# A change to a kernel

A Trainium2 kernel in raw Bass. Each change is traced through the code before it is run; then its result is given, and at the end why.

## The inputs

From the reference program:

~~~python
D_MODEL = 1024
BATCH = 1
SEQ = 256
DEPTH = 1
SB_HEADS = 8
SB_HEAD_DIM = 64
MLA_HEADS = 8
QK_NOPE_DIM = 64
QK_ROPE_DIM = 32
V_HEAD_DIM = 64
Q_LORA_RANK = 256
KV_LORA_RANK = 128
SB_WIDTH = SB_HEADS * SB_HEAD_DIM
MLA_WIDTH = MLA_HEADS * V_HEAD_DIM
D_MIX = SB_WIDTH + MLA_WIDTH
IN_COLS = 3 * SB_WIDTH + Q_LORA_RANK + KV_LORA_RANK + QK_ROPE_DIM
D_FF = 2816
CONV_WIDTH = 3
PLE_DIM = 256
Q_BLOCK = 128
ROPE_THETA = 10000.0
NORM_EPS = 1e-6
MAX_POS_OFFSET = 4096
CHUNK = 64
D_MIX_2 = D_MODEL
C_CONV = D_MIX_2 // 4
CONV_WIDTH_2 = 31
N_HEADS = 8
HEAD_DIM = 64
D_ATT = N_HEADS * HEAD_DIM
D_Q_LAT = 256
D_KV_LAT = 128
IDX_HEADS = 8
IDX_DIM = 64
TOPK_MAX = 256
C_POOL = D_MIX_2 // 4
POOL_WINDOWS = (2, 4, 8, 16)
POOL_GROUP = C_POOL // 4
N_GROUPS = 4
EXPERTS_PER_GROUP = 8
N_EXPERTS = N_GROUPS * EXPERTS_PER_GROUP
D_EXPERT = 512
MOE_BLOCK = 128
EPS = 1e-6
IN_SPLITS = (C_CONV, C_CONV, D_Q_LAT, D_KV_LAT, IDX_HEADS * IDX_DIM, IDX_DIM, IDX_HEADS, C_POOL)
def setup_inputs(seed=0):
    out = dict(first_inputs(seed))
    for name, value in second_inputs(seed + 1).items():
        if name != "x":
            out[name + "_2"] = value
    return out
def setup_inputs(seed=0):
    import zlib
    import numpy as np
    out = dict(_drawn_inputs(seed))
    spreads = {}
    factors = {'conv_b': 6.183,
     'g_ple_gate': 5.526,
     'b_ple_gate': 8.0,
     'norm1_g_2': 8.0,
     'conv_b_2': 52.749,
     'conv_ln_g_2': 8.0,
     'conv_ln_b_2': 50.986,
     'q_norm_g_2': 8.0,
     'kv_norm_g_2': 8.0,
     'w_uq_2': 3.159,
     'w_uk_2': 3.061,
     'pool_scale_2': 5.623,
     'norm2_g_2': 5.33,
     'router_g_b_2': 8.0,
     'router_e_b_2': 8.0}
    for name, (base, spread) in spreads.items():
        noise = np.random.default_rng([zlib.crc32(name.encode()), seed]).standard_normal(out[name].shape)
        drawn = base * np.exp(spread * noise) if base else spread * noise
        out[name] = __import__('jax').numpy.asarray(drawn.astype(out[name].dtype))
    for name, factor in factors.items():
        out[name] = (out[name] * factor).astype(out[name].dtype)
    return out
~~~

## The kernel

This version passes the check below. Parts that the changes do not touch are left out, as marked.

~~~python
import math
import itertools
import concourse.bass as bass
from concourse import mybir
from contextlib import ExitStack
import numpy as np
F32 = mybir.dt.float32
F32R = mybir.dt.float32r
I32 = mybir.dt.int32
ALU = mybir.AluOpType
ACT = mybir.ActivationFunctionType
AX = mybir.AxisListType
S = 256
# ... lines 14 to 59 left out
    def then_inc(self, signal, *key):
        signal.value += signal.step
        signal.at[key[0] if len(key) == 1 else key] = signal.value
        if self.ins is not None:
            self.ins.then_inc(signal.sem, signal.step)
        return (signal.sem, signal.value)
class Program:
# ... lines 67 to 69 left out
    def wait_ge(self, *marks):
        for mark in marks:
            if mark is None:
                continue
            sem, value = mark
            if value > self.passed.get(id(sem), 0):
                self.passed[id(sem)] = value
                if self.e is not None:
                    self.e.wait_ge(sem, value)
    def matmul(self, o, l, r, start, stop):
        return Issue(self.e and self.e.matmul(o, l, r, start=start, stop=stop, skip_group_check=True))
# ... lines 81 to 84 left out
    def copy(self, o, i, scale=1.0):
        return Issue(self.e and self.e.activation(o, i, ACT.Copy, scale=scale))
# ... lines 87 to 90 left out
    def tensor_tensor(self, o, a, b, op):
        return Issue(self.e and self.e.tensor_tensor(o, a, b, op))
# ... lines 93 to 106 left out
    def reduce(self, o, i, op):
        return Issue(self.e and self.e.tensor_reduce(o, i, AX.X, op))
# ... lines 109 to 113 left out
def build(nc, A, out):
    with ExitStack() as ctx:
# ... lines 116 to 129 left out
        yT = sb("yT", [128, 2048])
        with nc.sbuf_tensor("fr", [128, 17408], F32R) as fr:
            pass
        ar = sb("ar", [128, 17408])
# ... lines 134 to 138 left out
        misc = sb("misc", [128, 304])
        ps = ctx.enter_context(nc.psum_tensor("ps", [128, 8, 512], F32))
# ... lines 141 to 147 left out
        pe_mod, act_mod, dve_mod, pool_mod = signals("mod")
        pe_soft, act_soft, dve_soft, pool_soft = signals("soft")
# ... lines 150 to 154 left out
        pe_in2, act_in2, dve_in2, pool_in2 = signals("in2")
        pe_conv, act_conv, dve_conv, pool_conv = signals("conv")
        pe_out2, act_out2, dve_out2, pool_out2 = signals("out2")
# ... lines 158 to 171 left out
        def loaded(name, j, half=0):
            return ring_in[PLACE[name, j]][name, j, half]
        def col(name, k=0, n=1):
            o = COL[name][0] + k
            return cols[:, o:o + n]
# ... lines 177 to 179 left out
        def tile(buf, k, o=0):
            return buf[:, o + k * S:o + (k + 1) * S]
        def bank(b, lo=0, hi=512):
            return ps[:, b, lo:hi]
        def half(b, m):
            return ps[:, b, m * S:m * S + S]
        def wide(ap, n):
            return ap.rearrange("p (o t) -> p o t", o=1).broadcast_to([128, n, ap.shape[1]])
        def by(ap, n):
            return ap.rearrange("p (n t) -> p n t", t=n)
# ... lines 190 to 195 left out
        ident, ntri, ones = cn("ident"), cn("ntri"), cn("ones")
# ... lines 197 to 208 left out
        cmv = by(cm, 128)[:, 0:3:2, :]
        rcol, silu_c, mod, small = misc[:, 4:6], misc[:, 8:16], misc[:, 256:304], misc[:, 16:48]
# ... lines 211 to 230 left out
        partial, fac, mt, dg = misc[:, 56:60], misc[:, 72:78], yT, rb[:, 0, :]
# ... lines 232 to 234 left out
        def conv_place(j, part_):
            o = 1024 * (j % 2) + 512 * part_
            return yT[:, o:o + 512]
# ... lines 238 to 247 left out
        up, cacc, ctmp, qi, kiT, wiT = 0, 576, 1088, 1600, 2624, 2880
        cqn, ckvn, qu, qabs, vd, score = 3136, 3648, 3904, 4928, 6976, 8000
        rel, work, madd, p2, p4, p8, p16 = 8384, 9920, 10304, 10688, 11232, 11776, 12048
        pu, pmx, sA2, wT2, rwo, pwo = 12320, 12864, 13376, 14912, 16448, 16736
        UQ, UK, UV, RW = 0, 1024, 2048, 2560
        ut = misc[:, 128:256]
        upad = ar[:, up:up + 572].rearrange("p (c t) -> p c t", t=286)
        sig = ar[:, ctmp:ctmp + 512]
        acc = [ar[:, cacc + S * c:cacc + S * c + S] for c in range(2)]
        ki, wit, wi = ar[:, kiT:kiT + S], ar[64:72, wiT:wiT + S], misc[:, 80:96]
        sc, wk, ma = ar[:, score:score + 384], ar[:, work:work + 384], ar[:, madd:madd + 384]
        far = ar[0:64, score:score + 384].rearrange("p (c t) -> p c t", t=64)[:, 1:6:4, :]
        m8 = misc[:, 96:112]
        SPANS = ((0, 128, 0), (128, 384, 1))
        puv = ar[:, pu:pu + 544].rearrange("p (c t) -> p c t", t=272)
        mu, cvec = rb[:, 0, :], ar[:, cacc:cacc + 512]
        rw, pw = ar[:, rwo:rwo + 288], ar[:, pwo:pwo + 256]
        rw3 = rw.rearrange("p (k n) -> p k n", n=36)
# ... lines 266 to 272 stand in the diff
        sums = ar[:, 768:1024]
        TOKB = (2, 3, 4, 5)
        YB = (4, 5, 6, 7)
        def pview(o, c):
            return ar[:, o:o + 272 * c].rearrange("p (c t) -> p c t", t=272)
# ... lines 278 to 287 left out
        low, mxc = misc[:, 16:48], misc[:, 80:81]
        assert taken[0] <= 512
        rk = 1
        def bc(m, n):
            return m.broadcast_to([128, 2, n])
        def four(ap):
            return ap.rearrange("p j (g e) -> p j g e", e=8)
        def over_eight(ap):
            return ap.rearrange("p j (g o) -> p j g o", o=1).broadcast_to([128, 2, 4, 8])
        def fours(ap):
            return ap.rearrange("p (e o) -> p e o", o=1).broadcast_to([128, 4, 32])
# ... lines 299 to 309 left out
        part8, whole = misc[:, 16:32], misc[:, 32:38]
# ... lines 311 to 324 left out
        def expert_in(j):
            if j in more:
                return landed[f"again{j}" if j > 11 else f"more{j}"]["all"]
            return loaded("exps", j, int(j in (12, 13)))
# ... lines 329 to 334 left out
        def tensor(pe):
# ... lines 336 to 342 left out
            def turned_over(b, r):
                for j in range(2):
                    t = pe.matmul(bank(b, 128 * j, 128 * j + 128), r[:, j:j + 1].broadcast_to([128, 128]), ident, True, True)
                return t
# ... lines 347 to 437 left out
            for k in range(8):
# ... lines 439 to 452 left out
                if k == 3:
                    pe.wait_ge(act_lat["sq", 0])
                    for n in range(2):
                        t = pe.matmul(half(4, 0), ones, tile(sq, n), n == 0, n == 1)
                    t.then_inc(pe_lat, "norm", 0)
                    pe.wait_ge(act_lat["sq", 1])
                    pe.matmul(half(5, 0), ones, tile(sq, 0, 1024), True, True).then_inc(pe_lat, "norm", 1)
            stick_scores(2, act_stick["w", 0])
            stick_scores(3, act_stick["w", 1])
            for i in range(2):
                pe.wait_ge(pool_stick["w", i], act_lat["v", 1])
                weighted(i, pair(wT, i), vS, 6).then_inc(pe_stick, "values", i)
            for i in range(4):
                b = (4, 5, OB[1], OB[0])[i]
                pe.wait_ge(loaded("wqkv", 0), *((act_lat["root", 0], act_lat["root", 1]), (), (act_lat["v", 0],), (act_stick["o", 0],))[i])
# ... lines 468 to 485 left out
            for i in range(2, 4):
                pe.wait_ge(pool_stick["w", i], dve_lat["qm", 2])
                weighted(i, pair(wT, i), vS, 7).then_inc(pe_stick, "values", i)
# ... lines 489 to 491 left out
                    pe.matmul(ps[:, b + par, 0:128], ar[rows, q(par):q(par) + 128], ar[rows, k(par):k(par) + 128], True, True)
                    t = pe.matmul(ps[:, b + par, 128:384], ar[rows, q(par) + 128:q(par) + 256], ar[rows, k(par):k(par) + 256], True, True)
                t.then_inc(pe_soft, kind, "scores", i)
            def mla_scores(i):
                pe.wait_ge(act_lat["qm", 3], dve_lat["qm", 3], act_lat["km", 3], pool_lat["kr"],
# ... lines 497 to 503 stand in the diff
                pe.wait_ge(dve_soft[kind, "shares", i])
                for par in range(2):
                    for n, lo in ((0, 0), (1, 128), (2, 256)):
                        x = sbuf[:, par * 384 + lo:par * 384 + lo + 128]
                        t = pe.transpose(ps[:, b + par, n * 128:n * 128 + 128], x, ident)
                t.then_inc(pe_soft, kind, "turn", i)
            def values(kind, i, pbuf, v, *ready):
                pe.wait_ge(act_soft[kind, "turned", i], *ready)
                weighted(i, pbuf, v, OB[i // 2]).then_inc(pe_soft, kind, "values", i)
            mla_s, mla_p = (yT[:, 0:768], yT[:, 768:1536]), (ar[:, pA:pA + 768], sq[:, 1280:2048])
# ... lines 514 to 525 left out
            pe.matmul(half(7, 1), ones, sd[:, 0, :], True, True).then_inc(pe_wo, "total", 0)
            mla_scores(3)
            values("mla", 0, mla_p[0], vm, dve_lat["vm", 1], dve_lat["qm", 3])
            values("mla", 1, mla_p[1], vm)
# ... lines 530 to 533 left out
            values("mla", 2, mla_p[0], vm, act_wo["root", 0])
            mod_slot(6)
            values("mla", 3, mla_p[1], vm)
# ... lines 537 to 546 left out
            pe.wait_ge(act_soft["mla", "turned", 3])
            for n in range(2):
                for j in range(2):
                    out_products(j, n, range(4))
                    if (j, n) == (0, 0):
                        pe.wait_ge(dve_mod["mod", 0])
                        column_sums(5, [(tile(sq, k), act_wo["osq", k // 2]) for k in range(4)]).then_inc(pe_wo, "sums", 1)
                        pe.wait_ge(act_wo["sums", 1])
                        pe.matmul(half(5, 1), ones, sd[:, 1, :], True, True).then_inc(pe_wo, "total", 1)
# ... lines 556 to 616 left out
            def embed(j, n, *free):
                pe.wait_ge(loaded("wple", 0), landed["p"]["all"], *free)
# ... lines 619 to 652 left out
            turned_over(3, misc[:, 126:128]).then_inc(pe_joint, "ple", "over")
            mod_slot(11)
            pe.wait_ge(loaded("win2", 0), dve_gate["z", 0, 1], dve_gate["z", 1, 1])
            for k in range(8):
                pe.wait_ge(act_in2["h", k])
                for m in range(4):
                    t = pe.matmul(half(m // 2, m % 2), slot("win2", 0)[:, 512 * k + 128 * m:512 * k + 128 * m + 128], tile(hT, k),
                                  k == 0 and m % 2 == 0, k == 7)
            t.then_inc(pe_in2, "glu")
            mod_total(2, act_gate["e", 0, 1])
            def projected(o, j, step, lo, n=128):
                for k in range(8):
                    t = pe.matmul(o, slot("win2", j)[:, step * k + lo:step * k + lo + n], tile(hT, k), k == 0, k == 7)
                return t
            for j in range(2):
# ... lines 668 to 682 stand in the diff
                    t = pe.matmul(ps[:, b + par, 128:384], ar[rows, m + 128:m + 256], ki[rows, 0:256], True, True)
                t.then_inc(pe_in2, "scores", i)
            def column_root_sums(b, n, at):
                for j in range(2):
                    for k in range(n):
                        o = at + k * S + 128 * j
                        t = pe.matmul(ps[:, b, j:j + 1], sq[:, o:o + 128], ones[:, 0:1], j == 0 and k == 0, k == n - 1)
                return t
            for j in range(2):
                t = projected(half(4, j), 2, 512, 128 + 128 * j)
            t.then_inc(pe_conv, "cq")
            projected(half(6, 0), 2, 512, 384).then_inc(pe_conv, "ckv")
            for j in range(2):
                pe.wait_ge(loaded("win2", 3))
                t = projected(half(7, j), 3, 256, 128 * j)
                if j == 0:
                    pe.wait_ge(act_conv["sq", 0], act_in2["wi"])
                    column_root_sums(5, 2, 0).then_inc(pe_conv, "norm", 0)
                    pe.wait_ge(act_conv["sq", 1], act_in2["relu", 2])
                    column_root_sums(0, 1, 512).then_inc(pe_conv, "norm", 1)
            t.then_inc(pe_conv, "pool")
            pe.wait_ge(dve_conv["r", 0], act_conv["root", 0])
# ... lines 705 to 713 stand in the diff
                pe.wait_ge(loaded("wsm2", 0), act_conv["ckv"])
                for n in range(2):
                    for k in range(2):
                        pe.wait_ge(dve_conv["cq", k])
                        o = UQ + k * 512 + 256 * j + 128 * n
# ... lines 719 to 725 stand in the diff
                for par in range(2):
                    h = 2 * i + par
                    t = pe.matmul(half(b, par), slot("wsm2", 0)[:, UK + 128 * h:UK + 128 * h + 128], tile(ar, i, qu), True, True)
                    t.then_inc(pe_conv, "qa", i, par)
            for j in range(2):
                pe.wait_ge(act_conv["qa", j], dve_conv["ckv"])
# ... lines 732 to 738 stand in the diff
                              tile(yT, kk), b not in started, last)
                started.add(b)
                return t
            def mix_parts(i, ks):
                for n in range(2):
                    for k in ks:
                        mix_product(half(4 + i, n), 4 + i, i, k, n, False)
# ... lines 746 to 773 stand in the diff
            pe.wait_ge(loaded("wout2", 1))
            for kk in (0, 1, 6, 7, 2, 3):
                mix_product(bank(6, 0, S), 6, 2, kk, 0, False)
            def wout2_tile(k, ks):
                b, o = place[k]
                for kk in ks:
                    t = mix_product(bank(b, o, o + S), b, k // 2, kk, k % 2, kk == ks[-1])
                t.then_inc(pe_out2, "tile", k)
            def tile_logits(k):
                pe.wait_ge(dve_out2["x", k])
# ... lines 784 to 786 left out
                t.then_inc(pe_out2, "logits", k)
            pe.wait_ge(act_out2["at", 1])
            for k in range(4):
                wout2_tile(k, (4, 5))
            pe.wait_ge(pool_conv["rwg"])
# ... lines 792 to 812 left out
            pe.wait_ge(dve_out2["squares"])
            for j in range(2):
                t = pe.matmul(ps[:, ST, S + j:S + j + 1], sums[:, 128 * j:128 * j + 128], ones[:, 0:1], True, True)
# ... lines 816 to 820 left out
            pe.wait_ge(dve_route["M"], act_route["root"])
            pe.matmul(ps[:, rk, 0:64], ut, M.rearrange("p j n -> p (j n)"), True, False)
            pe.matmul(ps[:, rk, 32:64], ones, M[:, 0, :], False, True).then_inc(pe_route, "rank")
            def gather(g, n):
                b = 2 + n
                pe.wait_ge(dve_exp["chosen", g, 1], dve_exp["y", g - 1 if n or g == 1 else g - 2, n], act_exp["row", 1, 0] if g == 4 and n == 0 else None)
                for c in range(4):
                    k = 4 * n + c
                    for j in range(2):
                        t = pe.matmul(ps[:, b, 128 * c:128 * c + 128], yT[:, 1024 * j + 128 * k:1024 * j + 128 * k + 128],
# ... lines 831 to 934 left out
        def scalar(act):
            def row_root(o, i, dim):
                return act.activation(o, i, ACT.Sqrt, bias=eps, scale=1.0 / dim)
# ... lines 938 to 1033 left out
            def turned(kind, i, p):
# ... lines 1035 to 1146 left out
            for i, (f, n) in enumerate(DOWN_ORDER):
# ... lines 1148 to 1151 left out
                if (f, n) == (8, 1):
                    act.activation(misc[:, 2:3], eps, ACT.Sqrt).then_inc(act_down, "tables")
# ... lines 1154 to 1163 left out
            def gate_rounded(n, k):
                src, hi, _ = gate_part(n, k)
                act.wait_ge(loaded("wgate", n), pe_gate[1, 0, k] if n else pe_down[21, 1, 1])
                act.copy(hi, src).then_inc(act_gate, "hi", n, k)
            def gate_input(k):
                act.wait_ge(dve_joint["ffn", "x", k])
                act.copy(tile(fr, k, GX[0]), tile(xT, k), col("g_ple_gate", k)).then_inc(act_gate, "x_hi", k)
# ... lines 1171 to 1190 left out
            for n in range(2):
                for j in range(2):
# ... lines 1193 to 1196 left out
                    if n and j:
                        act.activation(misc[:, 2:3], eps, ACT.Sqrt).then_inc(act_gate, "tables")
# ... lines 1199 to 1204 left out
            for k in range(8):
                act.wait_ge(dve_in2["h", k])
                act.activation(tile(hT, k), tile(hT, k), ACT.Identity, bias=mod[:, k:k + 1]).then_inc(act_in2, "h", k)
            act.wait_ge(pe_in2["glu"])
            act.activation(sig, bank(1), ACT.Sigmoid).then_inc(act_in2, "gate")
# ... lines 1210 to 1219 stand in the diff
                act.wait_ge(pe_in2["scores", i], dve_in2["weighed", i - 2] if i > 1 else None)
                act.activation(as2(ar[:, rel + 768 * (i % 2):rel + 768 * (i % 2) + 768]), two(2 * (i % 2)), ACT.Relu).then_inc(act_in2, "relu", i)
            act.wait_ge(pe_conv["cq"])
            t = act.copy(yT[:, 0:512], bank(4)).then_inc(act_conv, "cq")
            act.wait_ge(t)
            act.activation(sq[:, 0:512], yT[:, 0:512], ACT.Square).then_inc(act_conv, "sq", 0)
            act.wait_ge(pe_conv["ckv"])
            t = act.copy(yT[:, 512:768], half(6, 0)).then_inc(act_conv, "ckv")
            act.wait_ge(t)
            act.activation(sq[:, 512:768], yT[:, 512:768], ACT.Square).then_inc(act_conv, "sq", 1)
            for i, (b, dim, c) in enumerate(((5, 256, 116), (0, 128, 120))):
                act.wait_ge(pe_conv["norm", i])
                row_root(misc[:, c:c + 2], ps[:, b, 0:2], dim).then_inc(act_conv, "root", i)
# ... lines 1233 to 1246 stand in the diff
            for j in range(2):
                act.wait_ge(pe_conv["vd", j])
                act.copy(ar[:, vd + 512 * j:vd + 512 * j + 512], bank((7, 5)[j])).then_inc(act_conv, "vd", j)
            act.wait_ge(dve_conv["dn"], dve_conv["cq", 1])
            for c in range(2):
                act.activation(tile(yT, c), acc[c], ACT.Silu, scale=col("ln_g", c), bias=col("ln_b", c)).then_inc(act_conv, "mix", c)
            dsa_s, dsa_p = ([pair(o, i) for i in range(2)] for o in (sA2, wT2))
            def dsa_out(p):
                act.wait_ge(pe_soft["dsa", "values", 2 * p + 1], dve_conv["ckv"])
                act.copy(yT[:, 512 + 512 * p:1024 + 512 * p], bank(OB[p])).then_inc(act_out2, "at", p)
# ... lines 1257 to 1263 stand in the diff
            shares("dsa", 2, dsa_s[0], 0.125)
            dsa_out(0)
            shares("dsa", 3, dsa_s[1], 0.125)
            turned("dsa", 2, dsa_p[0])
            turned("dsa", 3, dsa_p[1])
            dsa_out(1)
            act.tables("sqrt_and_others")
            for k in range(8):
                act.wait_ge(dve_out2["x", k], pool_out2["squares", k - 4] if k > 4 else None)
                act.activation(tile(sq, k % 4) if k else sums, tile(xT, k), ACT.Square).then_inc(act_out2, "xsq", k)
            act.wait_ge(pe_route["cols"])
            row_root(misc[:, 112:114], ps[:, ST, S:S + 2], 1024).then_inc(act_route, "root")
            act.wait_ge(dve_route["rh"], pe_out2["logits", 7])
            for n in (0, 2, 1, 3):
                act.wait_ge(pe_route["tokens", n])
                act.copy(yT[:, 512 * n:512 * n + 512], bank(TOKB[n]), misc[:, 114 + n // 2:115 + n // 2]).then_inc(act_route, "h", n)
# ... lines 1280 to 1283 left out
            def modulated(g, k, x):
                o = sq[:, 1024 * (g % 2) + 128 * k:1024 * (g % 2) + 128 * k + 128]
                act.activation(o, x, ACT.Identity, scale=gc[:, k:k + 1], bias=sh[:, k:k + 1]).then_inc(act_exp, "x", g, k)
# ... lines 1287 to 1294 left out
            act.wait_ge(dve_conv["gc"])
# ... lines 1296 to 1310 left out
            for i in range(5):
                lo, n = (256 * i, 256) if i < 3 else (768 + 128 * (i - 3), 128)
                for j in range(2):
                    act.wait_ge(pe_end["sum", j, i])
# ... lines 1315 to 1317 left out
            row_root(whole[:, 2:4], whole[:, 0:2], 1024).then_inc(act_end, "root")
# ... lines 1319 to 1322 left out
        def vector(dve):
# ... lines 1324 to 1452 left out
                dve.tensor_copy(ar[:, modp:modp + 512], bank(4 if s else 5)).then_inc(dve_mod, "sum", s)
            def mod_total(s):
                turned = ps[:, 5, 0:16].rearrange("p (c q) -> p q c", q=4)
                o, mb = (x.rearrange("p (q c) -> p q c", c=4) for x in (mod[:, 16 * s:16 * s + 16], col("mod_b", 16 * s, 16)))
                dve.wait_ge(pe_mod["total", s])
                dve.tensor_tensor(o, turned, mb, ALU.add).then_inc(dve_mod, "mod", s)
# ... lines 1459 to 1606 left out
            dve.wait_ge(pool_conv["ut"])
            dve.scalar_tensor_tensor(ut, ident, -1000.0, ut, ALU.mult, ALU.add).then_inc(dve_conv, "ut")
            t = dve.scalar_tensor_tensor(gc1, mod[:, 8:16], 1.0, col("norm1_g", 0, 8), ALU.add, ALU.mult).then_inc(dve_in2, "gain")
            dve.wait_ge(t, pe_joint["ple", "over"])
            for k in range(8):
                dve.scalar_tensor_tensor(tile(hT, k), tile(xT, k), gc1[:, k:k + 1], half(3, 0), ALU.mult, ALU.mult).then_inc(dve_in2, "h", k)
            mod_sum(2)
            mod_total(2)
            dve.wait_ge(act_in2["gate"], pool_conv["pad"])
            t = dve.tensor_tensor(upad[:, :, 30:286], by(bank(0), S), by(sig, S), ALU.mult).then_inc(dve_in2, "glu")
            dve.wait_ge(t)
            for c in range(2):
                dve.tensor_scalar(acc[c], upad[:, c, 0:S], col("conv_k2", 31 * c), col("conv_b2", c), ALU.mult, ALU.add).then_inc(
                    dve_conv, "tap", 0, c)
            for k in range(1, 31):
                for c in range(2):
                    dve.wait_ge(dve_conv["tap", k - 1, c])
                    dve.scalar_tensor_tensor(acc[c], upad[:, c, k:k + S], col("conv_k2", 31 * c + k), acc[c], ALU.mult, ALU.add).then_inc(
                        dve_conv, "tap", k, c)
            t = [None, None]
            for i in range(4):
                dve.wait_ge(act_in2["relu", i], act_in2["wi"])
                for par in range(2):
                    h = 2 * i + par
                    dve.wait_ge(t[1])
                    for lo, hi, c in SPANS:
# ... lines 1633 to 1635 left out
                        if h == 0:
                            t[c] = dve.tensor_scalar(o, x, w8, 0.0, ALU.mult, ALU.add).then_inc(dve_in2, "weighed", i)
                        else:
                            t[c] = dve.scalar_tensor_tensor(o, x, w8, o, ALU.mult, ALU.add).then_inc(dve_in2, "weighed", i)
            dve.wait_ge(t[1])
            t = dve.memset(far, OUTSIDE).then_inc(dve_in2, "far")
            dve.wait_ge(t)
            t = dve.tensor_copy(wk, sc).then_inc(dve_in2, "work")
            tw = [t, t]
            def top_rounds(n):
                for _ in range(n):
                    for lo, hi, c in SPANS:
                        dve.wait_ge(tw[c])
                        tw[c] = dve.max(m8[:, 8 * c:8 * c + 8], wk[:, lo:hi]).then_inc(dve_in2, "top")
                    for lo, hi, c in SPANS:
                        dve.wait_ge(tw[c])
                        tw[c] = dve.match_replace(wk[:, lo:hi], m8[:, 8 * c:8 * c + 8], wk[:, lo:hi], GONE).then_inc(dve_in2, "top")
            top_rounds(4)
            for i, c in enumerate((116, 120)):
                dve.wait_ge(act_conv["root", i])
                dve.reciprocal(misc[:, c + 2:c + 4], misc[:, c:c + 2]).then_inc(dve_conv, "r", i)
            top_rounds(3)
            dve.wait_ge(pe_conv["over", 0], act_conv["cq"])
            for k in range(2):
                dve.scalar_tensor_tensor(tile(ar, k, cqn), tile(yT, k), col("q_norm", k), half(5, 0), ALU.mult, ALU.mult).then_inc(dve_conv, "cq", k)
            dve.wait_ge(pe_conv["over", 1], act_conv["ckv"])
            dve.scalar_tensor_tensor(ar[:, ckvn:ckvn + S], yT[:, 512:768], col("kv_norm"), half(0, 0), ALU.mult, ALU.mult).then_inc(dve_conv, "ckv")
# ... lines 1663 to 1683 stand in the diff
                shares("dsa", i, dsa_s[i % 2])
            for k in range(8):
                b, o = place[k]
                dve.wait_ge(pe_out2["tile", k | 1 if k < 4 else k])
                dve.scalar_tensor_tensor(tile(xT, k), bank(b, o, o + S), mod[:, 16 + k:17 + k], tile(xT, k), ALU.mult, ALU.add).then_inc(dve_out2, "x", k)
            dve.wait_ge(pool_out2["squares", 6], act_out2["xsq", 7])
            dve.tensor_tensor(sums, sums, tile(sq, 3), ALU.add).then_inc(dve_out2, "squares")
            dve.wait_ge(act_route["root"])
            r_h = misc[:, 114:116]
            dve.reciprocal(r_h, misc[:, 112:114]).then_inc(dve_route, "rh")
            dve.wait_ge(pe_out2["logits", 7], dve_route["rh"], pool_conv["pm"], pool_conv["rwg"])
            for j in range(2):
                t = dve.scalar_tensor_tensor(lg[:, j, :], ps[:, LG, 36 * j:36 * j + 36], r_h[:, j:j + 1], rbias, ALU.mult, ALU.add).then_inc(
                    dve_route, "lg", j)
            dve.wait_ge(t)
            t = dve.reduce(gm[:, :, 0], lg[:, :, 0:4], ALU.max).then_inc(dve_route, "gm")
            dve.wait_ge(t)
            t = dve.tensor_tensor(goh, lg[:, :, 0:4], bc(gm, 4), ALU.is_equal).then_inc(dve_route, "gis")
            rv = cn("rev")[:, 0:4].rearrange("p (o n) -> p o n", o=1).broadcast_to([128, 2, 4])
# ... lines 1703 to 1705 left out
            t = dve.reduce(gm2[:, :, 0], goh, ALU.max).then_inc(dve_route, "gm2")
            dve.wait_ge(t)
            t = dve.tensor_tensor(goh, goh, bc(gm2, 4), ALU.is_equal).then_inc(dve_route, "goh")
            dve.tensor_tensor(gdiff, lg[:, :, 0:4], bc(gm, 4), ALU.subtract).then_inc(dve_route, "gdiff")
            dve.memset(few, 3.0e38).then_inc(dve_route, "few")
            dve.wait_ge(t)
            t = dve.tensor_scalar(away, goh, BIG, BIG, ALU.mult, ALU.subtract).then_inc(dve_route, "away")
# ... lines 1713 to 1725 left out
            def choose(g):
                dve.wait_ge(*((pe_exp["gather", g - 2, 7], pool_exp["weighed", g - 2, 1]) if g > 1 else ()),
                            dve_route["key"] if g else None)
                for j in range(2):
                    k, nth = (key[:, j, 4 * g:4 * g + 4], cn("iota")) if g else (ps[:, rk, 32 * j:32 * j + 4], low)
                    nb = nth.rearrange("p (o c) -> p o c", o=1).broadcast_to([128, 4, 32])
                    dve.tensor_tensor(choice_part(S_, g, j), fours(k), nb, ALU.is_equal).then_inc(dve_exp, "chosen", g, j)
            def modulated(g, k, x):
                o = sq[:, 1024 * (g % 2) + 128 * k:1024 * (g % 2) + 128 * k + 128]
                dve.tensor_scalar(o, x, gc[:, k:k + 1], sh[:, k:k + 1], ALU.mult, ALU.add).then_inc(dve_exp, "x", g, k)
# ... lines 1736 to 1756 left out
            t = dve.tensor_tensor(denom, denom, gs, ALU.mult).then_inc(dve_route, "both")
# ... lines 1758 to 1802 left out
        def gpsimd(pool):
# ... lines 1804 to 1806 left out
            def spread_cond(i, t, *free):
# ... lines 1808 to 1811 left out
                return pool.tensor_copy(by(c, 32)[:, :, 0], silu_c).then_inc(pool_mod, "cond", i)
# ... lines 1813 to 1822 left out
            t = pool.tensor_copy(ar[R, km:km + 2048].rearrange("p (h t) -> p h t", t=S),
                                 ar[R, rt:rt + S].rearrange("p (o t) -> p o t", o=1).broadcast_to([32, 8, S])).then_inc(pool_lat, "kr")
# ... lines 1825 to 1830 left out
            def rest(signal, key, src, hi, lo, t, ready):
                pool.wait_ge(t, ready)
                return pool.tensor_tensor(lo, src, hi.bitcast(F32), ALU.subtract).then_inc(signal, *key)
# ... lines 1834 to 1855 left out
                for k in ks:
                    t = rest(pool_gate, ("lo", n, k), *gate_part(n, k), t, act_gate["hi", n, k])
            pool.wait_ge(t, dve_joint["ple", "x", 7])
            t = pool.memset(ar[:, up:up + 576], 0.0).then_inc(pool_conv, "pad")
            pool.wait_ge(t)
# ... lines 1861 to 1873 stand in the diff
            t = pool.tensor_tensor(pview(p4, 2)[:, :, 16:272], pview(p2, 2)[:, :, 16:272], pview(p2, 2)[:, :, 14:270],
                                   ALU.add).then_inc(pool_conv, "p4")
            q4, q8 = pview(p4, 2)[:, 1:2, :], pview(p8, 1)
            pool.wait_ge(t)
            t = pool.tensor_tensor(q8[:, :, 16:272], q4[:, :, 16:272], q4[:, :, 12:268], ALU.add).then_inc(pool_conv, "p8")
            pool.wait_ge(t)
            t = pool.tensor_tensor(pview(p16, 1)[:, :, 16:272], q8[:, :, 16:272], q8[:, :, 8:264], ALU.add).then_inc(pool_conv, "p16")
            for lo, src, c in ((0, p2, 0), (64, p4, 0), (0, p8, 1), (64, p16, 1)):
                o = CON["rcount"][0] + S * c
                pool.wait_ge(t, landed["rcount"]["all"])
                t = pool.tensor_tensor(ar[lo:lo + 64, pmx + S * c:pmx + S * c + S], ar[lo:lo + 64, src + 16:src + 272],
                                       con[lo:lo + 64, o:o + S], ALU.mult).then_inc(pool_conv, "mean", c)
# ... lines 1886 to 1894 stand in the diff
            for k in range(1, 7):
                pool.wait_ge(t, act_out2["xsq", k], act_out2["xsq", 0])
                t = pool.tensor_tensor(sums, sums, tile(sq, k % 4), ALU.add).then_inc(pool_out2, "squares", k)
            for g in range(GROUPS):
                for j in range(2):
# ... lines 1900 to 1902 left out
        def used(name, j, half=1):
# ... lines 1904 to 1911 left out
            return {
# ... lines 1913 to 1915 left out
                ("wgate", 1): (dve_gate["lo", 1, 6], pool_gate["lo", 1, 7]), ("win2", 0): (pe_in2["glu"],), ("win2", 1): (pe_in2["qi", 1],),
                ("win2", 2): (pe_conv["ckv"],), ("win2", 3): (pe_conv["pool"],), ("wsm2", 0): (pe_conv["vd", 1], pool_conv["rw"]),
                ("wout2", 0): (pe_out2["tile", 3],), ("wout2", 1): (pe_out2["tile", 7],)}[name, j]
        def sync(sp):
# ... lines 1920 to 1926 left out
            def ring_load(name, j):
                n = {("win", 3): 3584, ("wqkv", 0): 3072, ("wdown", 5): 2048, ("wple", 0): 2048, ("win2", 3): 2048,
# ... lines 1929 to 2117 left out
        for main, over in engines:
# ... lines 2119 to 2162 left out
def lay_out(I):
# ... lines 2164 to 2195 left out
        for half in range(2):
# ... lines 2197 to 2223 left out
    ki = w[:, 1408:1472]
# ... lines 2225 to 2262 left out
~~~

## The check

Each version is built for the chip and then run in the instruction-level simulator with its race detector on. The run must end, and the outputs must be finite and agree with the reference within bounds. A version can fail by a data race, a semaphore race, a deadlock, NaN or inf, wrong values, a read of memory that it has not written, or a refusal by the build. The simulator fills memory that was never written with NaN and refuses most reads of bytes that still belong to an earlier tile.

## Change 1, to the kernel above

~~~diff
--- before.py
+++ after.py
@@ -266,7 +266,7 @@
         gc, gc1, sh = misc[:, 48:56], misc[:, 64:72], mod[:, 24:32]
         rwg = ar[:, ctmp:ctmp + 288]
         rbias = col("router_b", 0, 36)
-        rwsh, rsum = ar[:, p2:p2 + 288], ar[:, p4:p4 + 36]
+        rwsh, rsum = ar[:, pwo + 256:pwo + 544], ar[:, pwo + 544:pwo + 580]
         LG, ST = 0, 1
         place = {k: (4 + k // 2, S * (k % 2)) for k in range(4)}
         place.update({4: (6, 0), 5: (2, 0), 6: (7, 0), 7: (3, 0)})
@@ -497,7 +497,7 @@
                            act_soft["mla", "turned", i - 2] if i > 1 else act_stick["w", 2 + i])
                 scores("mla", i, lambda par: qm + S * (2 * i + par), 0, lambda par: km + S * (2 * i + par), 0, slice(0, 96))
             def dsa_scores(i):
-                pe.wait_ge(act_conv["qa", i], dve_conv["ckv"], act_soft["dsa", "turned", i - 2] if i > 1 else dve_conv["dn"])
+                pe.wait_ge(act_conv["qa", i], dve_conv["ckv"], act_soft["dsa", "turned", i - 2] if i > 1 else dve_conv["dn"] if i else None)
                 scores("dsa", i, lambda par: qabs + S * (2 * i + par), 0, lambda par: ckvn, 0, slice(0, 128))
             def turn(kind, i, sbuf):
                 b = 2 * (i % 2)
@@ -668,15 +668,16 @@
                 pe.wait_ge(loaded("win2", 1), (act_joint["ple", "rroot"], dve_in2["h", 7])[j])
                 projected(half(2 + j, 0), 1, 512, 256 * j)
                 projected(half(2 + j, 1), 1, 512, 256 * j + 128).then_inc(pe_in2, "qi", j)
-            pe.wait_ge(loaded("win2", 2), dve_mod["sum", 2])
-            projected(ps[0:72, 4, 0:S], 2, 512, 0, 72).then_inc(pe_in2, "ki")
+                if j == 0:
+                    pe.wait_ge(loaded("win2", 2), dve_mod["sum", 2])
+                    projected(ps[0:72, 4, 0:S], 2, 512, 0, 72).then_inc(pe_in2, "ki")
             pe.wait_ge(act_in2["wit"], dve_mod["mod", 2])
             for j in range(2):
                 t = pe.matmul(ps[:, 5, 8 * j:8 * j + 8], wit[:, 128 * j:128 * j + 128], ident[64:72, 64:72], True, True)
             t.then_inc(pe_in2, "wi")
             for i in range(4):
                 b = 2 * (i % 2)
-                pe.wait_ge(act_in2["ki"], act_in2["qi", 1], act_in2["relu", i - 2] if i > 1 else None, dve_in2["glu"])
+                pe.wait_ge(act_in2["ki"], act_in2["qi", min(i, 1)], act_in2["relu", i - 2] if i > 1 else None, dve_in2["glu"])
                 for par in range(2):
                     rows, m = slice(64 * par, 64 * par + 64), qi + S * i
                     pe.matmul(ps[:, b + par, 0:128], ar[rows, m:m + 128], ki[rows, 0:128], True, True)
@@ -705,9 +706,9 @@
             turned_over(5, misc[:, 118:120]).then_inc(pe_conv, "over", 0)
             pe.wait_ge(dve_conv["r", 1], act_conv["root", 1])
             turned_over(0, misc[:, 122:124]).then_inc(pe_conv, "over", 1)
-            pe.wait_ge(dve_conv["tap", 30, 1], act_in2["relu", 2])
+            pe.wait_ge(dve_conv["tap", 30, 1], act_in2["relu", 3])
             for k in range(2):
-                t = pe.matmul(half(1, 0), ones, tile(ar, k, cacc), k == 0, k == 1)
+                t = pe.matmul(half(3, 0), ones, tile(ar, k, cacc), k == 0, k == 1)
             t.then_inc(pe_conv, "mu")
             for j in range(2):
                 b = 4 if j == 0 else 6
@@ -719,7 +720,7 @@
                         t = pe.matmul(half(b, n), slot("wsm2", 0)[:, o:o + 128], tile(ar, k, cqn), k == 0, k == 1)
                 t.then_inc(pe_conv, "qu", j)
             pe.wait_ge(act_conv["dsq"], act_conv["mu"])
-            column_root_sums(1, 2, 768).then_inc(pe_conv, "norm", 2)
+            column_root_sums(3, 2, 768).then_inc(pe_conv, "norm", 2)
             for i in range(4):
                 b = (7, 5, 4, 6)[i]
                 pe.wait_ge(act_conv["qu", i // 2], (act_conv["pool"], dve_conv["cq", 1], None, None)[i])
@@ -732,7 +733,9 @@
                 pe.matmul(bank((7, 5)[j]), ar[:, ckvn + 128 * j:ckvn + 128 * j + 128], slot("wsm2", 0)[:, UV:UV + 512],
                           True, True).then_inc(pe_conv, "vd", j)
             pe.wait_ge(dve_conv["r", 2], act_conv["root", 2])
-            turned_over(1, misc[:, 126:128]).then_inc(pe_conv, "over", 2)
+            turned_over(3, misc[:, 126:128]).then_inc(pe_conv, "over", 2)
+            pe.wait_ge(dve_out2["rsum"], act_conv["qa", 3])
+            pe.matmul(ps[:, 6, 0:36], ones, rsum, True, True).then_inc(pe_out2, "rbias")
             started = set()
             def mix_product(o, b, i, kk, n, last):
                 t = pe.matmul(o, slot("wout2", i // 2)[:, kk * 512 + 256 * (i % 2) + 128 * n:kk * 512 + 256 * (i % 2) + 128 * n + 128],
@@ -746,28 +749,27 @@
             dsa_s, dsa_p = ([pair(o, i) for i in range(2)] for o in (sA2, wT2))
             dsa_scores(0)
             dsa_scores(1)
-            pe.wait_ge(pool_conv["rw"], act_conv["vd", 1], pool_conv["pm"])
+            pe.wait_ge(pool_conv["rw"], act_conv["vd", 0], pool_conv["pm"])
             for c in range(2):
-                t = pe.matmul(half(5, c), pw[:, 128 * c:128 * c + 128], tile(ar, c, pmx), True, True)
+                t = pe.matmul(half(7, c), pw[:, 128 * c:128 * c + 128], tile(ar, c, pmx), True, True)
                 t.then_inc(pe_out2, "pool", c)
             pe.wait_ge(loaded("wout2", 0), act_conv["mix", 1], act_conv["qa", 2])
             mix_parts(0, (0, 1))
+            pe.wait_ge(act_conv["vd", 1])
+            mix_parts(1, (0, 1))
             turn("dsa", 0, dsa_s[0])
-            pe.wait_ge(act_out2["pool", 1])
-            mix_parts(1, (0, 1))
-            pe.wait_ge(dve_out2["rsum"], act_conv["vd", 0])
-            pe.matmul(ps[:, 7, 0:36], ones, rsum, True, True).then_inc(pe_out2, "rbias")
             dsa_scores(2)
             turn("dsa", 1, dsa_s[1])
-            values("dsa", 0, dsa_p[0], vd, act_conv["vd", 1], act_conv["qa", 3])
+            values("dsa", 0, dsa_p[0], vd, act_conv["vd", 1], dve_out2["rbias"])
             dsa_scores(3)
+            pe.wait_ge(act_out2["pool", 1])
             mix_parts(0, (6, 7))
             values("dsa", 1, dsa_p[1], vd)
             mix_parts(1, (6, 7))
             turn("dsa", 2, dsa_s[0])
             pe.wait_ge(act_out2["at", 0])
             mix_parts(0, (2, 3))
-            values("dsa", 2, dsa_p[0], vd, dve_out2["rbias"])
+            values("dsa", 2, dsa_p[0], vd, act_out2["pool", 1])
             turn("dsa", 3, dsa_s[1])
             mix_parts(1, (2, 3))
             values("dsa", 3, dsa_p[1], vd)
@@ -1210,10 +1212,11 @@
             for j in range(2):
                 act.wait_ge(pe_in2["qi", j])
                 act.copy(ar[:, qi + 512 * j:qi + 512 * j + 512], bank(2 + j)).then_inc(act_in2, "qi", j)
-            act.wait_ge(pe_in2["ki"])
-            act.copy(ki[0:64, :], ps[0:64, 4, 0:S]).then_inc(act_in2, "ki_top")
-            act.copy(wit, ps[64:72, 4, 0:S], 512 ** -0.5).then_inc(act_in2, "wit")
-            act.copy(ki[64:128, :], ps[0:64, 4, 0:S]).then_inc(act_in2, "ki")
+                if j == 0:
+                    act.wait_ge(pe_in2["ki"])
+                    act.copy(ki[0:64, :], ps[0:64, 4, 0:S]).then_inc(act_in2, "ki_top")
+                    act.copy(wit, ps[64:72, 4, 0:S], 512 ** -0.5).then_inc(act_in2, "wit")
+                    act.copy(ki[64:128, :], ps[0:64, 4, 0:S]).then_inc(act_in2, "ki")
             act.wait_ge(pe_in2["wi"])
             act.copy(wi, ps[:, 5, 0:16]).then_inc(act_in2, "wi")
             for i in range(4):
@@ -1233,14 +1236,14 @@
             act.wait_ge(pe_conv["pool"], pool_conv["zero"])
             act.copy(puv[:, :, 16:272], by(bank(7), S)).then_inc(act_conv, "pool")
             act.wait_ge(pe_conv["mu"])
-            act.copy(mu, half(1, 0), 1.0 / 256).then_inc(act_conv, "mu")
+            act.copy(mu, half(3, 0), 1.0 / 256).then_inc(act_conv, "mu")
             act.wait_ge(pool_conv["d"])
             act.activation(sq[:, 768:1280], cvec, ACT.Square).then_inc(act_conv, "dsq")
             for j in range(2):
                 act.wait_ge(pe_conv["qu", j])
                 act.copy(ar[:, qu + 512 * j:qu + 512 * j + 512], bank(4 + 2 * j)).then_inc(act_conv, "qu", j)
             act.wait_ge(pe_conv["norm", 2])
-            row_root(misc[:, 124:126], ps[:, 1, 0:2], 256).then_inc(act_conv, "root", 2)
+            row_root(misc[:, 124:126], ps[:, 3, 0:2], 256).then_inc(act_conv, "root", 2)
             for i in range(4):
                 act.wait_ge(pe_conv["qa", i, 1])
                 act.copy(ar[:, qabs + 512 * i:qabs + 512 * i + 512], bank((7, 5, 4, 6)[i])).then_inc(act_conv, "qa", i)
@@ -1257,7 +1260,7 @@
             shares("dsa", 0, dsa_s[0], 0.125)
             act.wait_ge(pe_out2["pool", 1])
             for c in range(2):
-                act.copy(tile(yT, 6 + c), half(5, c), col("pool_scale", c)).then_inc(act_out2, "pool", c)
+                act.copy(tile(yT, 6 + c), half(7, c), col("pool_scale", c)).then_inc(act_out2, "pool", c)
             shares("dsa", 1, dsa_s[1], 0.125)
             turned("dsa", 0, dsa_p[0])
             turned("dsa", 1, dsa_p[1])
@@ -1663,21 +1666,21 @@
             top_rounds(1)
             dve.wait_ge(tw[1])
             dve.tensor_scalar(ma, wk, -3.3e38, -BIG, ALU.is_ge, ALU.mult).then_inc(dve_in2, "mask")
+            dve.wait_ge(pool_conv["rwsh"])
+            dve.reduce(rsum, rwsh.rearrange("p (k n) -> p n k", n=36), ALU.add).then_inc(dve_out2, "rsum")
             dve.wait_ge(act_conv["root", 2])
             dve.reciprocal(misc[:, 126:128], misc[:, 124:126]).then_inc(dve_conv, "r", 2)
             dve.wait_ge(pe_conv["over", 2], pool_conv["d"])
-            dve.tensor_tensor(by(cvec, S), by(cvec, S), wide(half(1, 0), 2), ALU.mult).then_inc(dve_conv, "dn")
+            dve.tensor_tensor(by(cvec, S), by(cvec, S), wide(half(3, 0), 2), ALU.mult).then_inc(dve_conv, "dn")
             dve.scalar_tensor_tensor(gc, mod[:, 32:40], 1.0, col("norm2_g", 0, 8), ALU.add, ALU.mult).then_inc(dve_conv, "gc")
+            dve.wait_ge(pe_out2["rbias"])
+            dve.tensor_tensor(rbias, ps[:, 6, 0:36], col("router_b", 0, 36), ALU.add).then_inc(dve_out2, "rbias")
             dsa_s, dsa_mask = [pair(sA2, i) for i in range(2)], ma.rearrange("p (o n) -> p o n", o=1).broadcast_to([128, 2, 384])
             dve.wait_ge(dve_in2["mask"])
             for i in range(2):
                 maxima("dsa", i, dsa_s[i], dsa_mask, 0.125)
-            dve.wait_ge(pool_conv["rwsh"])
-            dve.reduce(rsum, rwsh.rearrange("p (k n) -> p n k", n=36), ALU.add).then_inc(dve_out2, "rsum")
             for i in range(2):
                 shares("dsa", i, dsa_s[i])
-            dve.wait_ge(pe_out2["rbias"])
-            dve.tensor_tensor(rbias, ps[:, 7, 0:36], col("router_b", 0, 36), ALU.add).then_inc(dve_out2, "rbias")
             for i in range(2, 4):
                 maxima("dsa", i, dsa_s[i % 2], dsa_mask, 0.125)
             for i in range(2, 4):
@@ -1861,13 +1864,16 @@
             t = pool.memset(ar[:, p2:pu + 544], 0.0).then_inc(pool_conv, "zero")
             pool.wait_ge(t)
             t = pool.tensor_tensor(ut, ones, ntri, ALU.add).then_inc(pool_conv, "ut")
-            pool.wait_ge(t, act_conv["mu"])
-            t = pool.tensor_tensor(by(cvec, S), by(cvec, S), wide(mu, 2), ALU.subtract).then_inc(pool_conv, "d")
             w = slot("wsm2", 0)
             pool.wait_ge(t, loaded("wsm2", 0))
             t = pool.tensor_copy(rw, w[:, RW:RW + 288]).then_inc(pool_conv, "rw_copy")
             pool.wait_ge(t)
             t = pool.tensor_copy(pw, w[:, RW + 288:RW + 544]).then_inc(pool_conv, "rw")
+            pool.wait_ge(t, dve_mod["mod", 2])
+            t = pool.tensor_tensor(rwsh.rearrange("p (k n) -> p k n", n=36), rw3,
+                                   sh.rearrange("p (k o) -> p k o", o=1).broadcast_to([128, 8, 36]), ALU.mult).then_inc(pool_conv, "rwsh")
+            pool.wait_ge(t, act_conv["mu"])
+            t = pool.tensor_tensor(by(cvec, S), by(cvec, S), wide(mu, 2), ALU.subtract).then_inc(pool_conv, "d")
             pool.wait_ge(t, act_conv["pool"])
             t = pool.tensor_tensor(pview(p2, 2)[:, :, 16:272], puv[:, :, 16:272], puv[:, :, 15:271], ALU.add).then_inc(pool_conv, "p2")
             pool.wait_ge(t)
@@ -1886,9 +1892,6 @@
             pmv = by(ar[:, pmx:pmx + 512], S)
             pool.wait_ge(t)
             t = pool.tensor_tensor(pmv, pmv, puv[:, :, 16:272], ALU.subtract).then_inc(pool_conv, "pm")
-            pool.wait_ge(t, dve_mod["mod", 2])
-            t = pool.tensor_tensor(rwsh.rearrange("p (k n) -> p k n", n=36), rw3,
-                                   sh.rearrange("p (k o) -> p k o", o=1).broadcast_to([128, 8, 36]), ALU.mult).then_inc(pool_conv, "rwsh")
             pool.wait_ge(t, dve_conv["gc"], dve_in2["glu"])
             t = pool.tensor_tensor(rwg.rearrange("p (k n) -> p k n", n=36), rw3,
                                    gc.rearrange("p (k o) -> p k o", o=1).broadcast_to([128, 8, 36]), ALU.mult).then_inc(pool_conv, "rwg")
~~~

### Trace

1. Hunks, in order.
 - `rwsh`/`rsum` move from `p2`/`p4` to `ar` 16992:17280 and 17280:17316.
 - `dsa_scores(0)` drops its wait on `dve_conv["dn"]`.
 - PE issues `ki` (bank 4) between `qi` 0 and `qi` 1; index scores 0 wait only `qi` 0.
 - `mu`, `norm 2` and `over 2` move from bank 1 to bank 3, and `mu` waits `relu 3`.
 - The rbias matmul moves to bank 6, before the DSA scores.
 - Pool projection goes from bank 5 to bank 7; `mix_parts(1,(0,1))` moves ahead of `turn 0`; the `values` 0 and 2 waits change.
 - ACT copies `ki` before `qi` 1 and reads banks 3 and 7 to match.
 - DVE does rsum before `r 2`, and rbias before the maxima.
 - Pool does `rw_copy`, `rw` and `rwsh` before `d`.

2. Space. `rwo` 16448 + 288 = 16736 = `pwo`; `pw` ends at 16992. `rwsh` ends at 17280 and `rsum` at 17316, inside 17408. Neither overlaps `rw`, `pw` or `wT2` (14912 to 16448). The reduce reads 288 columns, all written by the pool's multiply (8 x 36), behind `dve.wait_ge(pool_conv["rwsh"])`. The matmul reads `rsum` behind `dve_out2["rsum"]`. Nothing unwritten is read.

3. The `ki` move. PE: `qi` 0 into bank 2, then wait `loaded("win2", 2)` and `dve_mod["sum", 2]`, then `ki` into bank 4, then `qi` 1 into bank 3. Could `win2` 2 need `qi` 1 first? The release of `win2` 0 is `pe_in2["glu"]`, already issued; only `win2` 1's release is `qi` 1. The ring's `PLACE` is left out, but `win2` 2 replacing `win2` 1 would need a one-slot ring, which nothing printed suggests. `dve_mod["sum", 2]` comes before DVE's `mod_total(2)`, and DVE's preceding `h` work is already needed by PE's glu. No cycle shows.

4. ACT order becomes `qi` 0, `ki_top`, `wit`, `ki`, `qi` 1, `wi`. PE's `wi` matmul waits `wit`, which needs only `pe_in2["ki"]`. Scores i=0 read `qi`+0:256, inside the 512 columns of copy 0, and write banks 0 and 1. Bank 0 was read by DVE glu, which is waited for, and glu itself waits for the gate sigmoid's read of bank 1. Scores i=1 write banks 2 and 3 and wait `qi` 1, so both copies out have finished. i=3 uses banks 2 and 3 after `relu 1`. Closed.

5. Bank 3. The last scores there are i=3, read by `relu 3`. PE now waits `act_in2["relu", 3]` before `half(3, 0)`. ACT `mu` reads it, `norm 2` waits `act_conv["mu"]`, root 2 reads columns 0:2, `over 2` waits root 2, and DVE `dn` reads after `over 2`. The next writer is `dsa_scores(1)` with b=2, banks 2 and 3, which still waits `dn`. Every pair is ordered.

6. `dsa_scores(0)` without `dn` writes banks 0 and 1. Bank 0 held `norm 1` (root 1 on ACT, earlier than `qa` 0) and `over 1`, read by DVE `ckv`: both waited for. Bank 1 held index scores 2, read by `relu 2`, before `qa` 0 on ACT. Its inputs are `qabs` and `ckvn`, covered by the same waits. `cvec` is not among them. Closed.

7. Bank 6. `qa` 3 is bank 6; `pe.wait_ge(dve_out2["rsum"], act_conv["qa", 3])` precedes rbias. DVE reads it after `pe_out2["rbias"]`. `values("dsa", 0)` now waits `dve_out2["rbias"]`. `OB` is left out, but the former waits (`qa` 3 for values 0, rbias in bank 7 for values 2) indicate 6 and 7. Rbias values are waited for before bank 6 is overwritten.

8. Bank 7. `vd` 0 sits there and its copy is waited for before the pool matmuls. ACT reads `half(7, c)` after both. `values("dsa", 2)` waits `act_out2["pool", 1]`. Bank 5: `vd` 1 is copied before `mix_parts(1,(0,1))`. Two `start=True` writes into halves of bank 7 clear bits, not data, as the Trainium skill's PSUM page states; neither half accumulates later, so both stay right. Tiles 6 and 7 of `yT` are read by `mix_parts(0,(6,7))` after the explicit pool wait. The first product in each of banks 4 and 5 still starts its group.

9. Deadlock over rbias. DVE: mask, rsum (needs `rwsh`), `r 2` (needs root 2), `dn` (needs `over 2` and `d`), then wait rbias. PE: `norm 2`, `qa`, `vd`, `over 2`, rbias. ACT: `mu`, `dsq`, `qu`, root 2, `qa` 0..3. PE rbias needs rsum, already issued, and `qa` 3, which needs no DVE step after rsum. DVE then continues to the maxima. ACT's mix waits `dn`, which precedes the rbias wait. No loop.

10. Deadlock in the DSA part. PE: scores 0, scores 1, pool, mixes, `turn 0`, scores 2. ACT does shares 0, the pool copy, shares 1, then turned 0. DVE maxima 0 and 1 need scores 0 and 1 only. Pool `pm` depends on `act_conv["pool"]` and `landed["rcount"]`, both earlier. `turn 0` waits shares 0, whose ACT half precedes the pool copy. It runs forward.

11. Pool reorder. `d` now sits behind `loaded("wsm2", 0)` and `mod 2`. PE's `qu` already waits for that load before it waits `dsq`, so the load cannot need PE work behind `qu`, and likely not `d`. `mod 2` is far earlier. `rwsh` reads `sh`, `mod` 24:32, which belongs to s=1, earlier than mod 2. `rwg` still follows `rwsh` on the same queue with a wait on t, and reads `rw3` untouched.

12. Does losing the `act_conv["mu"]` wait before `rw_copy` expose `ar` 16448 to 16992? `modp` is a region of `ar` whose offset is left out. `mod_sum(2)` writes it and PE's `mod_total(2)` reads it. `rwsh` itself waits `mod 2`, so it is ordered after both. `rw_copy` and `rw` have only the wsm2 load, which follows release of an earlier ring slot. An overlap cannot be shown from the printed lines. Gate-phase users lie before `dve_joint["ple", "x", 7]`, waited for by the pool at `pad`. This stays the one residual doubt.

13. Weighing. Banks 3, 6 and 7 each have a closed reader-to-writer chain, no cycle appears, and the arithmetic is unchanged. The riskiest printed access is `dsa_scores(0)` without `dn`, closed by `dve_conv["ckv"]` and the move of the norm to bank 3. A race on the earlier `rw_copy` is the leading alternative. The forecast is a pass.

Verdict before the run: it passes the check (chance of passing: 80 in 100).

### Result

The version passed the check. It also gave the right result on a Trainium2 chip.

## Why change 1 passed

A near version failed with a data race:

~~~text
PsumBankConflict: PSUM bank conflict (core 0): Activation READ(ps) and the earlier PE WRITE(ps) both use PSUM bank 3, partitions 0-31, and nothing orders them: the earlier instruction is PE instruction #2227 and engine Activation is only synchronized with PE instructions through #2217.
Prior Instruction I-3792 :  PE Matmult out=[dt.float32@ps_set+1664:[[4096, 128], [1, 256]]] in=[dt.float32@ar_set+1116736:[[17408, 64], [1, 256]], dt.float32@ar_set+1116096:[[17408, 64], [1, 128]]] start_tensor_calc=True stop_tensor_calc=True tile_size=(64, 128) tile_position=(64, 0)  update:S[pe_in2]++1
[cut]
~~~

From that version to this one:

~~~diff
--- before.py
+++ after.py
@@ -678,5 +678,5 @@
             for i in range(4):
                 b = 2 * (i % 2)
-                pe.wait_ge(act_in2["ki"], act_in2["qi", i // 2], act_in2["relu", i - 2] if i > 1 else None, dve_in2["glu"])
+                pe.wait_ge(act_in2["ki"], act_in2["qi", min(i, 1)], act_in2["relu", i - 2] if i > 1 else None, dve_in2["glu"])
                 for par in range(2):
                     rows, m = slice(64 * par, 64 * par + 64), qi + S * i
~~~

The change puts `ki` and its copies between `qi` 0 and `qi` 1 and lets the first index scores start on copy 0 alone. The tight place is i = 1. Its stationary slice, columns 256:512 of `qi`, comes entirely from copy 0, so the data alone would not require `act_in2["qi", 1]`. Its outputs are the constraint: b = 2 * (1 % 2) = 2, so it writes banks 2 and 3, while ACT's copy for j = 1 reads `bank(2 + j)`, bank 3.

The line that keeps this right is `act_in2["qi", min(i, 1)]`. It gives index 0 for i = 0, which writes banks 0 and 1, and index 1 for i = 1, 2, 3.

The near version used `i // 2`, which gives 0 for i = 1. The message reports an Activation read and a PE write in bank 3 with nothing ordering them. The write starts at 1664 = 3 * 512 + 128 and takes 256 columns, which matches `ps[:, b + par, 128:384]` with b + par = 3. It updates `pe_in2`. Only the wait index differs between the two versions.

The deciding rule is the message's: accesses by two engines to one PSUM bank in the same 32-partition quadrant need an order. The Trainium skill's PSUM page says the chip does not arbitrate such a collision: it raises an error and readers mostly get wrong data. The near version on a chip: not run.

The trace in hindsight. The forecast was right. Step 4 decided it: scores i = 1 "write banks 2 and 3 and wait `qi` 1". That is the wait which the near version lacked, although step 13 named `dsa_scores(0)` as the riskiest access instead. Step 3 rested on the left-out `PLACE`, step 7 inferred `OB`, and step 12 left `modp` open. The passing check reports no conflict for these in the simulator, and the chip run gave the right result, but neither prints the omitted values.

To carry over. When a consumer is started earlier by waiting on an earlier copy, check both the data it reads and the PSUM banks it overwrites: a later copy may still be reading one of those banks.
